# A change to a kernel

A Trainium2 kernel in raw Bass. Each change is traced through the code before it is run; then its result is given, and at the end why.

## The inputs

From the reference program:

~~~python
D_MODEL = 1024
BATCH = 1
SEQ = 2048
DEPTH = 1
CHUNK = 64
SSD_EXPAND = 2
SSD_INNER = SSD_EXPAND * D_MODEL
SSD_HEADDIM = 64
SSD_HEADS = SSD_INNER // SSD_HEADDIM
SSD_GROUPS = 4
SSD_STATE = 128
SSD_CONV = 4
SSD_CONV_DIM = SSD_INNER + 2 * SSD_GROUPS * SSD_STATE
DT_MIN = 0.001
DT_MAX = 0.1
SC_WIDTH = D_MODEL
SC_CONV = 3
N_BRANCHES = 2
_S0 = SSD_INNER
_S1 = _S0 + SSD_CONV_DIM
_S2 = _S1 + SSD_HEADS
_S3 = _S2 + SC_WIDTH
_S4 = _S3 + SC_WIDTH
_S5 = _S4 + SC_WIDTH
IN_DIM = _S5 + N_BRANCHES * D_MODEL
IN_SPLITS = (_S0, _S1, _S2, _S3, _S4, _S5)
N_EXPERTS = 32
TOP_K = 4
EXPERT_FF = D_MODEL
SWIGLU_LIMIT = 7.0
SWIGLU_ALPHA = 1.702
DN_ALPHA = (2.0 * DEPTH) ** 0.25
DN_BETA = (8.0 * DEPTH) ** -0.25
LN_EPS = 1e-5
RMS_EPS = 1e-5
N_ADA = 6
kernel_name = 'hybrid_ssd_shortconv_moe_deepnorm'
_drawn_inputs = setup_inputs
def setup_inputs(seed: int = 0) -> dict:
    key = jax.random.key(seed)
    ks = jax.random.split(key, 26)
    L, D = DEPTH, D_MODEL
    def nrm(k, shape, scale):
        return jax.random.normal(k, shape, jnp.float32) * scale
    dt0 = jnp.exp(jax.random.uniform(ks[7], (L, SSD_HEADS), jnp.float32,
                                     minval=math.log(DT_MIN), maxval=math.log(DT_MAX)))
    return {
        'x': nrm(ks[0], (BATCH, SEQ, D), 1.0),
        'c': nrm(ks[1], (BATCH, D), 1.0),
        'w_ada': nrm(ks[2], (L, D, N_ADA * D), D ** -0.5),
        'b_ada': nrm(ks[3], (L, N_ADA * D), 0.02),
        'w_in': nrm(ks[4], (L, D, IN_DIM), D ** -0.5),
        'conv_ssd_w': nrm(ks[5], (L, SSD_CONV, SSD_CONV_DIM), SSD_CONV ** -0.5),
        'conv_ssd_b': nrm(ks[6], (L, SSD_CONV_DIM), 0.02),
        'dt_bias': dt0 + jnp.log(-jnp.expm1(-dt0)),
        'a_log': jnp.log(jax.random.uniform(ks[8], (L, SSD_HEADS), jnp.float32, minval=1.0, maxval=16.0)),
        'd_skip': 1.0 + nrm(ks[9], (L, SSD_HEADS), 0.02),
        'ssd_norm_w': 1.0 + nrm(ks[10], (L, SSD_INNER), 0.02),
        'w_ssd_out': nrm(ks[11], (L, SSD_INNER, D), DN_BETA * SSD_INNER ** -0.5),
        'conv_short_w': nrm(ks[12], (L, SC_CONV, SC_WIDTH), SC_CONV ** -0.5),
        'w_short_out': nrm(ks[13], (L, SC_WIDTH, D), DN_BETA * SC_WIDTH ** -0.5),
        'b_gate': nrm(ks[14], (L, N_BRANCHES * D), 0.02),
        'w_o': nrm(ks[15], (L, D, D), DN_BETA * D ** -0.5),
        'ln1_g': 1.0 + nrm(ks[16], (L, D), 0.02),
        'ln1_b': nrm(ks[17], (L, D), 0.02),
        'w_router': nrm(ks[18], (L, D, N_EXPERTS), D ** -0.5),
        'b_router': nrm(ks[19], (L, N_EXPERTS), 0.01),
        'w_gu': nrm(ks[20], (L, N_EXPERTS, D, 2 * EXPERT_FF), D ** -0.5),
        'b_gu': nrm(ks[21], (L, N_EXPERTS, 2 * EXPERT_FF), 0.02),
        'w_down': nrm(ks[22], (L, N_EXPERTS, EXPERT_FF, D), DN_BETA * EXPERT_FF ** -0.5),
        'b_down': nrm(ks[23], (L, N_EXPERTS, D), 0.02),
        'ln2_g': 1.0 + nrm(ks[24], (L, D), 0.02),
        'ln2_b': nrm(ks[25], (L, D), 0.02),
    }
def setup_inputs(seed=0):
    import zlib
    import numpy as np
    out = dict(_drawn_inputs(seed))
    spreads = {}
    factors = {'conv_ssd_b': 8.0,
     'd_skip': 25.625,
     'ssd_norm_w': 24.592,
     'b_gate': 8.0,
     'b_router': 4.356,
     'b_gu': 8.0,
     'b_down': 8.0,
     'ln2_g': 8.285,
     'ln2_b': 8.033}
    for name, (base, spread) in spreads.items():
        noise = np.random.default_rng([zlib.crc32(name.encode()), seed]).standard_normal(out[name].shape)
        drawn = base * np.exp(spread * noise) if base else spread * noise
        out[name] = __import__('jax').numpy.asarray(drawn.astype(out[name].dtype))
    for name, factor in factors.items():
        out[name] = (out[name] * factor).astype(out[name].dtype)
    return out
~~~

## The kernel

This version passes the check below. Parts that the changes do not touch are left out, as marked.

~~~python
import math
from contextlib import ExitStack
import concourse.bass as bass
from concourse import mybir
F32 = mybir.dt.float32
F32R = mybir.dt.float32r
I32 = mybir.dt.int32
U32 = mybir.dt.uint32
ALU = mybir.AluOpType
ACT = mybir.ActivationFunctionType
AX = mybir.AxisListType
P = 128
D = 1024
SEQ = 2048
KD = D // P
TT = SEQ // P
INNER = 2 * D
HEADS = 32
HD = 64
GROUPS = 4
HG = HEADS // GROUPS
NSTATE = 128
CONV = 4
# ... lines 24 to 32 left out
BANK = 512
N_Z = INNER // P
N_XBC = (INNER + 2 * GROUPS * NSTATE) // P
# ... lines 36 to 39 left out
ROW_XBC = 0
ROW_Z = ROW_XBC + N_XBC
ROW_Q = ROW_Z + N_Z
ROW_GATE = ROW_Q + N_SC
# ... lines 44 to 48 left out
SH1, SC1 = 0, KD
# ... lines 50 to 53 left out
def wait(eng, sem, value):
    if isinstance(value, int) and value <= 0:
        return
    eng.wait_ge(sem, value)
def apart(eng, S):
    eng.sem_inc(S.passed, 1)
# ... lines 60 to 81 left out
class Chain:
    def __init__(self, eng, sem):
        self.eng, self.sem, self.n, self.k = eng, sem, 0, 0
# ... lines 85 to 92 left out
def stack(ctx, nc, phase):
    def sb(name, shape, dt=F32):
        return ctx.enter_context(nc.sbuf_tensor(f"{phase}_{name}", shape, dt))
    def ps(name, shape, dt=F32):
        return ctx.enter_context(nc.psum_tensor(f"{phase}_ps_{name}", shape, dt))
    return sb, ps
def product(pe, out, lhs, rhs, steps):
    parts = ((0, 0), (0, 1), (1, 0))
    for k in range(steps):
        for n, (a, b) in enumerate(parts):
            last = pe.matmul(out, lhs[a](k), rhs[b](k), start=(k == 0 and n == 0), stop=(k == steps - 1 and n == 2))
    return last
# ... lines 105 to 140 stand in the diff
            b = (g - 1) * self.GROUP + j
            apart(pool, S)
            pool.dma_start(S.ada_d[0:1, b * BANK:(b + 1) * BANK], self.strip(self.bias[g - 1], j)).then_inc(self.row_out, 16)
# ... lines 144 to 153 stand in the diff
        sb, ps = stack(ctx, nc, "nin")
        R = 4
# ... lines 156 to 164 stand in the diff
        st = [sb(f"st{i}", [P, 2, 6]) for i in range(R)]
        mv = [sb(f"mv{i}", [P, 2]) for i in range(R)]
# ... lines 167 to 176 stand in the diff
                                      "bias_zero", "plus_one", "dt_rounded", "dt_split"))
        bgu_in, bgu_plus, bgu_out = sem("nin_bgu_in"), sem("nin_bgu_plus"), sem("nin_bgu_out")
# ... lines 179 to 213 stand in the diff
                pool.memset(S.eps[:], EPS).then_inc(consts, 1)
                pool.wait_ge(consts, 2)
                pool.affine_select(out=S.tri[:], in_=S.ones[:], pattern=[[1, P]], compare_op=ALU.is_ge, fill=0.0,
                                   base=0, channel_multiplier=-1).then_inc(consts, 1)
# ... lines 218 to 229 stand in the diff
                pool.dma_start(S.b_gu_d[:, 0:FF], A["b_gu"][:, 0:FF]).then_inc(bgu_out, 16)
# ... lines 231 to 235 left out
                pool.wait_ge(bias_in, 16 * GROUP * (NG - 1))
                for g in range(1, NG):
                    for j in range(GROUP):
                        if ((g - 1) * GROUP + j) * BANK // D == ADA_SC2:
                            one = S.ones[j * STRIP:j * STRIP + 1, 0:1].to_broadcast([1, BANK])
                            pool.tensor_tensor(M.strip(M.bias[g - 1], j), M.strip(M.bias[g - 1], j), one, ALU.add).then_inc(plus_one, 1)
                M.store(pool, S, 1)
                pool.wait_ge(plus_one, 2)
# ... lines 244 to 270 stand in the diff
                last.then_inc(turned, 1)
# ... lines 272 to 285 stand in the diff
                def root(t):
# ... lines 287 to 306 stand in the diff
                for t in range(TT + 2):
# ... lines 308 to 310 left out
                        act.wait_ge(table, 2)
# ... lines 312 to 321 stand in the diff
            def _(dve):
                def statistics(t):
                    s = t % R
                    dve.wait_ge(x_in[s], 16 * (t // R + 1))
                    for half in range(2):
                        dve.bn_stats(st[s][:, half, :], xt[s][:, half * BANK:(half + 1) * BANK]).then_inc(halves, 1)
# ... lines 328 to 337 left out
                def low(t):
                    dve.wait_ge(rounded, t + 1)
                    cols = slice(t * P, (t + 1) * P)
                    dve.tensor_tensor(h_lo[:, :, cols], ht[t % 2][:], h_hi[:, :, cols].bitcast(F32),
                                      ALU.subtract).then_inc(split, 1)
                columns = psC.rearrange("p m j -> p j m")
                half = GROUP // 2
                def by_block(t):
# ... lines 346 to 353 stand in the diff
                shift, scale = slice(SH1, SH1 + KD), slice(SC1, SC1 + KD)
                dve.tensor_tensor(by_block(S.modT[:, shift]), columns[:, 0:half, :], by_block(b_col[:, shift]), ALU.add).then_inc(table, 1)
                dve.tensor_tensor(by_block(b_col[:, scale]), columns[:, half:GROUP, :], by_block(b_col[:, scale]), ALU.add).then_inc(biased, 1)
                dve.wait_ge(biased, 1)
                dve.tensor_scalar(S.modT[:, scale], b_col[:, scale], 1.0, None, ALU.add).then_inc(table, 1)
                for t in range(TT + 3):
# ... lines 360 to 364 left out
                        low(t - 3)
# ... lines 366 to 373 stand in the diff
    with ExitStack() as ctx:
        sb, ps = stack(ctx, nc, "dec")
        W = TT * HEADS
        bias, alog, loads = S.dt_bias, S.dt_alog, S.dt_in
# ... lines 378 to 380 left out
        e = sb("e", [P, W])
        u = sb("u", [P, W])
        um = sb("um", [P, W])
        zero = sb("zero", [P, W])
# ... lines 385 to 393 stand in the diff
            sem("dec_stored"), sem("dec_tail"))
        heads_done, heads_kept = M.heads_done, M.heads_kept
        def per_tile(t):
            return t[:].rearrange("p (t h) -> p t h", h=HEADS)
# ... lines 398 to 408 stand in the diff
            @block.tensor
            def _(pe):
                steps_of(pe, M, h_hi, h_lo, slice(SEQ - P, SEQ)).then_inc(heads_done, 1)
                for t in range(TT):
# ... lines 413 to 447 stand in the diff
                chain.step(dve.scalar_tensor_tensor(out=av[:], in0=v[:], scalar=-1.0, in1=v[:], op0=ALU.mult, op1=ALU.max))
# ... lines 449 to 460 left out
                dve.scalar_tensor_tensor(out=per_tile(la), in0=per_tile(S.dt), scalar=-1.0,
                                         in1=a[:].unsqueeze(1).to_broadcast([P, TT, HEADS]), op0=ALU.mult,
                                         op1=ALU.mult).then_inc(la_ready, 1)
                dve.wait_ge(sums, 1)
                dve.tensor_copy(S.acum[:], psA[:]).then_inc(la_ready, 1)
# ... lines 466 to 484 stand in the diff
            sp.dma_start(w[:], A["w_in_t"][bass.ds(n * P, P), :].rearrange("p (k m) -> p k m", k=KD)).then_inc(w_in, 16)
        def round_w(act, n, s):
            act.wait_ge(w_in, 16 * n + 16)
            wait(act, done, n - 1)
            act.copy(w_hi[s][:], w[:]).then_inc(w_rounded, 1)
        def split_w(dve, n, s):
            dve.wait_ge(w_rounded, n + 1)
# ... lines 492 to 497 stand in the diff
        sb, ps = stack(ctx, nc, "prj")
        TB = SEQ // BANK
        ob = [sb(f"out{i}", [P, SEQ]) for i in range(2)]
        c_sb = sb("c", [P, SEQ])
        cx = sb("cx", [P, SEQ])
# ... lines 503 to 509 stand in the diff
        zero = sb("zero", [P, D])
# ... lines 511 to 515 left out
        def kinds(eng, xbc, z, short):
# ... lines 517 to 524 left out
            with eng.Fori(0, N_SC // 2) as r:
                for s in range(2):
                    for part in range(2):
                        short(C0 + r * 4 + s * 2 + part, r * 2 + s, s, part)
# ... lines 529 to 539 stand in the diff
                    sp.dma_start(S.parts_d[i * HEADS:(i + 1) * HEADS, :], part).then_inc(parts_out, 16)
                def load(q, s):
                    if not (isinstance(q, int) and 2 * q + s < 2):
                        load_w(sp, 2 * q + s)
                pipeline(sp, N_WHOLE, 2, [(0, load)])
                load_w(sp, N_WHOLE)
            @block.tensor
# ... lines 547 to 552 stand in the diff
                        last = product(pe, psP[s][:, b * BANK:(b + 1) * BANK],
                                       [lambda k, x=x: x[:, k, :] for x in (w_hi[s], w_lo[s])],
                                       [lambda k, x=x: x[:, k, b * BANK:(b + 1) * BANK] for x in (h_hi, h_lo)], KD)
                    last.then_inc(done, 1)
                pipeline(pe, N_WHOLE, 2, [(0, tile)])
# ... lines 558 to 564 stand in the diff
                    wait(act, stored[s], 8 * (ROW_XBC + i - s))
                    act.activation(ob[s][:], psP[s][:], ACT.Identity, bias=cb[:, bass.ds(i, 1)],
                                   scale=cw[:, bass.ds(i * CONV + CONV - 1, 1)]).then_inc(act_part, 1)
                    act.wait_ge(drained, n + 1)
                    act.activation(ob[s][:], ob[s][:], ACT.Silu).then_inc(act_out, 1)
                def z(n, i, s):
                    ahead(n, s)
                    act.wait_ge(stored[s], 8 * (ROW_Z + i - s))
                    act.activation(ob[s][:], psP[s][:], ACT.Silu).then_inc(act_out, 1)
                def short(n, i, s, part):
                    ahead(n, part)
# ... lines 576 to 582 stand in the diff
                act.copy(middle.bitcast(F32R), sums).then_inc(sums_high, 1)
                act.wait_ge(parts_out, 48)
                act.wait_ge(params, 64)
                kinds(act, xbc, z, short)
            @block.vector
# ... lines 588 to 594 stand in the diff
                    chain.item(i, CONV - 2)
                    for shift in range(1, CONV):
                        ins = dve.scalar_tensor_tensor(out=ob[s][:, shift:], in0=psP[s][:, :SEQ - shift],
# ... lines 598 to 609 left out
                def short(n, i, s, part):
                    ahead(n, part)
                    first = N_XBC * (CONV - 2)
# ... lines 613 to 616 left out
                    if part == 1:
                        dve.wait_ge(done, n + 1)
                        dve.tensor_tensor(cx[:], psP[part][:], c_sb[:], ALU.mult).then_inc(drained, 1)
# ... lines 620 to 624 left out
                        for shift in range(1, SCONV):
                            chain.step(dve.scalar_tensor_tensor(out=ob[s][:, shift:], in0=cx[:, :SEQ - shift],
# ... lines 627 to 633 stand in the diff
                dve.wait_ge(sums_high, 2)
                dve.wait_ge(sums_rest, 1)
                dve.tensor_tensor(low, sums, middle, ALU.subtract).then_inc(sums_rest, 1)
# ... lines 637 to 657 left out
def scan_tiles(nc, A, S, sem, sems, h_hi, h_lo, w_hi, w_lo, gb, w_split, done, load_w, round_w, split_w):
    with ExitStack() as ctx:
        sb, ps = stack(ctx, nc, "ssd")
        GT = HG * HD // P
# ... lines 662 to 664 left out
        STEPS = 3 * KD
        PER = BANKS * STEPS // UNITS
        HALF = PER // 2
        NOUT = 3
        HH = HG // 2
        PARTS = 3 * HEADS
# ... lines 671 to 688 left out
        psP = ps("p", [P, 2, BANK])
        psA = ps("acum", [P, HG, P])
# ... lines 691 to 707 left out
        def heads(t, u):
# ... lines 709 to 716 left out
        def bank_rows(B):
            n = B // TB
            row = ROW_Q + n // 3 if is_q(B) else ROW_GATE + n // 3 * 2 + n % 3
# ... lines 720 to 724 left out
        with nc.Block() as block:
            @block.sync
            def _(sp):
                def load_x(u):
                    g, c = place(u)
                    s, cols = u % 2, slice(c * P, (c + 1) * P)
                    wait(sp, turned, u - 1)
                    wait(sp, cs_ready, later(u - 2) if u > 1 else 0)
                    wait(sp, xs_ready, u - 1)
                    apart(sp, S)
                    for dst, row in ((bT[s], ROW_XBC + N_Z + g), (cT[s], ROW_XBC + N_Z + GROUPS + g)):
                        sp.dma_start(dst[:], S.rows_d[row * P:(row + 1) * P, cols]).then_inc(xb_in[s], 16)
                    row = ROW_XBC + g * GT
                    sp.dma_start(xT[s][:], S.rows_d[row * P:(row + GT) * P, cols].rearrange("(a p) t -> p a t", p=P)).then_inc(xb_in[s], 16)
# ... lines 739 to 743 left out
                def load_z(u):
# ... lines 745 to 747 left out
                    row = ROW_Z + g * GT
# ... lines 749 to 772 left out
            def _(pe):
                def bank_step(i):
                    B, k, part = i // STEPS, i % STEPS // 3, i % 3
# ... lines 776 to 807 left out
                def back(u):
# ... lines 809 to 815 left out
                    for h in range(HG):
                        rows, cols = slice(h % 2 * HD, (h % 2 + 1) * HD), slice(h // 2 * P, (h // 2 + 1) * P)
# ... lines 818 to 907 left out
            def _(dve):
                def spread_sums(u, half):
# ... lines 910 to 912 left out
                    first = g * HG + half * HH
# ... lines 914 to 991 left out
def branches(nc, A, S, sem, sems):
    with ExitStack() as ctx:
        sb, ps = stack(ctx, nc, "brn")
        KY, KQ = INNER // P, KD
        ITEMS = KY + KQ
        NU = D // P
        TB = SEQ // BANK
        NRAW, NSQ = 8, 4
# ... lines 1000 to 1006 left out
        HALF = ITEMS // 2
        w = [sb(f"w{c}", [P, HALF, P]) for c in range(2)]
        w_hi = [sb(f"w_hi{i}", [P, ITEMS, P], F32R) for i in range(2)]
        w_lo = [sb(f"w_lo{i}", [P, ITEMS, P], F32R) for i in range(2)]
# ... lines 1011 to 1014 left out
        psA = [ps(f"a{i}", [P, BANK]) for i in range(2)]
        psB = [ps(f"b{i}", [P, BANK]) for i in range(2)]
        psQ = ps("squares", [P, BANK])
        raw_in, w_in, gates_in = sems("brn_raw", NRAW), sems("brn_w", 2), sems("brn_gates", 2)
# ... lines 1019 to 1034 left out
                def load_w(u, n, s, tb):
                    for c in range(2):
                        wait(sp, w_split, 2 * u - 1 + c)
                        apart(sp, S)
                        sp.dma_start(w[c][:], A["w_branch_t"][bass.ds(n * P, P), c * HALF * P:(c + 1) * HALF * P]
                                     .rearrange("p (k m) -> p k m", k=HALF)).then_inc(w_in[c], 16)
# ... lines 1041 to 1045 left out
                def load(u, n, s, tb):
                    load_w(u, n, s, tb)
                    load_gates(u, n, s, tb)
# ... lines 1049 to 1100 left out
                def round_w(u, n, s):
                    wait(act, unit_done, u - 1)
                    for c in range(2):
                        act.wait_ge(w_in[c], 16 * u + 16)
                        act.copy(w_hi[s][:, c * HALF:(c + 1) * HALF, :], w[c][:]).then_inc(w_rounded, 1)
# ... lines 1106 to 1135 left out
                def split_w(u, n, s):
                    for c in range(2):
                        part = slice(c * HALF, (c + 1) * HALF)
                        dve.wait_ge(w_rounded, 2 * u + c + 1)
                        dve.tensor_tensor(w_lo[s][:, part, :], w[c][:], w_hi[s][:, part, :].bitcast(F32), ALU.subtract).then_inc(w_split, 1)
# ... lines 1141 to 1218 left out
        sb, ps = stack(ctx, nc, "mix")
# ... lines 1220 to 1231 left out
        R = 4
        def ring(name, shape, dt=F32):
            return [sb(f"{name}{i}", shape, dt) for i in range(R)]
        xt, r, x1, xn = ring("x", [P, D]), ring("r", [P, D]), ring("x1", [P, D]), ring("xn", [P, D])
# ... lines 1236 to 1239 left out
        psT = ps("t", [P, KD, P])
        psL = ps("logits", [P, BANK])
        par_in, wo_rounded, wo_split = (sem(f"mix_{n}") for n in ("params", "wo_rounded", "wo_split"))
# ... lines 1243 to 1260 left out
                def load_x(t):
                    wait(sp, summed, t - R + 1)
                    apart(sp, S)
                    sp.dma_start(xt[t % R][:], A["x"][t * P:(t + 1) * P, :]).then_inc(x_in[t % R], 16)
# ... lines 1265 to 1457 left out
def route(nc, A, S, sem, sems):
    with ExitStack() as ctx:
        sb, ps = stack(ctx, nc, "rt")
        E = EXPERTS
# ... lines 1462 to 1496 left out
        psR = ps("rank", [P, TT * E])
        psC = ps("count", [P, TT * E])
        psK = ps("tokens", [P, BANK])
        psE = ps("experts", [P, BANK])
# ... lines 1501 to 1620 left out
def experts(nc, A, S, sem, sems):
    with ExitStack() as ctx:
        sb, ps = stack(ctx, nc, "moe")
        F2 = 2 * FF
        KF = FF // P
        NB = 4
        U = 2048
# ... lines 1628 to 1633 left out
        w_hi, w_lo = ([sb(f"{n}{i}", [P, U], F32R) for i in range(NB)] for n in ("w_hi", "w_lo"))
# ... lines 1635 to 1641 left out
        psD = ps("down", [P, D])
        psT = ps("t", [P, KD, P])
# ... lines 1644 to 1891 left out
def combine(nc, A, S, sem, sems, out):
    with ExitStack() as ctx:
        sb, ps = stack(ctx, nc, "fin")
        R = 6
        Y = 4
        B = 4
# ... lines 1898 to 1911 left out
        psT = sums[0:E3, 2 * D:2 * D + SEQ]
# ... lines 1913 to 1918 left out
        with nc.Block() as block:
# ... lines 1920 to 1941 left out
            def _(pe):
# ... lines 1943 to 1947 left out
                for t in range(TT):
# ... lines 1949 to 1952 left out
                    for c in range(D // BANK):
                        cols = slice(c * BANK, (c + 1) * BANK)
                        pe.matmul(psB[t % B][:, cols], alpha[:], S.rows_of(t)[:, cols], start=True, stop=False)
                    pe.wait_ge(gated, t + 1)
                    for c in range(D // BANK):
                        cols = slice(c * BANK, (c + 1) * BANK)
# ... lines 1959 to 1963 left out
                    for c in range(D // BANK):
                        cols = slice(c * BANK, (c + 1) * BANK)
# ... lines 1966 to 1992 left out
            def _(dve):
# ... lines 1994 to 2016 left out
                dve.tensor_scalar(alpha[:], S.ident[:], DN_ALPHA, None, ALU.mult).then_inc(alpha_ready, 1)
# ... lines 2018 to 2022 left out
                dve.tensor_tensor(d_part[low, :], psT[low, :], d_high[low, :].bitcast(F32), ALU.subtract).then_inc(dense_ready, 1)
                dve.wait_ge(bdn_high, 1)
                dve.wait_ge(bdn_gated, 1)
                dve.tensor_tensor(b_part[mid, :], b_dn[mid, :], b_high[mid, :].bitcast(F32), ALU.subtract).then_inc(bdn_ready, 1)
# ... lines 2027 to 2031 left out
def build(nc, A, out):
    with ExitStack() as top:
        in_use = []
        def sem(name):
            in_use.append(nc.alloc_semaphore(name=name))
            return in_use[-1]
# ... lines 2038 to 2041 left out
        def sems(name, n):
            return [sem(f"{name}{i}") for i in range(n)]
        def dram(name, shape, dt=F32):
            return nc.dram_tensor(name, shape, dt).ap()
        S = Shared()
        S.passed = nc.alloc_semaphore(name="passed")
        S.ada_d = dram("ada_scratch", (1, 4 * D))
        S.rows_d = dram("rows_scratch", (N_ROWS * P, SEQ))
        S.acum_d = dram("acum_scratch", (HEADS, SEQ))
        S.parts_d = dram("parts_scratch", (3 * HEADS, SEQ))
        S.y_d = dram("y_scratch", (INNER, SEQ))
        S.mixin_d = dram("mixin_scratch", (D, SEQ))
        S.x1_d = dram("x1_scratch", (SEQ, D))
        S.h2_d = dram("h2_scratch", (SEQ, D))
        S.b_gu_d = dram("b_gu_scratch", (EXPERTS, 2 * FF))
        S.sum_d = dram("sum_scratch", (SEQ + P, D))
        sb, _ = stack(top, nc, "keep")
        S.ident = sb("ident", [P, P])
        S.tri = sb("tri", [P, P])
        S.ones = sb("ones", [P, P])
        S.eps = sb("eps", [P, 1])
        with ExitStack() as ctx:
            sb, _ = stack(ctx, nc, "table")
            S.modT = sb("modT", [P, 2 * KD])
            S.silu_c = sb("silu_c", [P, KD])
# ... lines 2067 to 2069 left out
            S.chunk_decay = sb("chunk_decay", [P, TT * HEADS])
            with ExitStack() as hctx:
                sb, _ = stack(hctx, nc, "h")
# ... lines 2073 to 2087 stand in the diff
        S.logits = sb("logits", [P, TT * EXPERTS])
        S.dense = S.logits
        S.slot_token = sb("slot_token", [P, MOE_COLS], I32)
        S.slot_home = sb("slot_home", [P, MOE_COLS], I32)
        S.slot_prob = sb("slot_prob", [P, MOE_COLS])
        S.expert = sb("expert", [P, MOE_COLS], I32)
        S.fresh = sb("fresh", [P, MOE_COLS], I32)
        S.tiles = sb("tiles", [P, 3], I32)
        with ExitStack() as mctx:
            sb, _ = stack(mctx, nc, "mix")
            S.wo, S.m = [sb(f"wo{i}", [P, D]) for i in range(4)], [sb(f"m{i}", [P, KD, P]) for i in range(2)]
            S.ta, S.mixin_out = [sb(f"out{i}", [P, BANK]) for i in range(2)], sems("brn_stored", 2)
            S.wo_in, S.m_in = sems("mix_wo", 4), sems("mix_in", 2)
            branches(nc, A, S, sem, sems)
            mix_out(nc, A, S, sem, sems)
        sb, _ = stack(top, nc, "keep")
        S.w_gu = [sb(f"w_gu{c}", [P, D * 2 * FF // GU_ROWS]) for c in range(GU_ROWS // P)]
        S.gu_in, S.x1_in = sems("gu_in", len(S.w_gu)), sems("x1_in", len(S.w_gu))
        S.rows_of = lambda t: S.w_gu[t // 4][:, t % 4 * D:(t % 4 + 1) * D]
        route(nc, A, S, sem, sems)
        experts(nc, A, S, sem, sems)
        combine(nc, A, S, sem, sems, out)
        in_use.append(S.passed)
        release_semaphores()
def layouts(i):
# ... lines 2113 to 2116 left out
    w_in = i["w_in"][0]
# ... lines 2118 to 2136 left out
        "w_in_t": col_tiles(w_main),
# ... lines 2138 to 2162 left out
    arrays, A = {}, {}
# ... lines 2164 to 2166 left out
        A[name] = nc.dram_tensor(f"in_{name}", a.shape, mybir.dt.from_np(a.dtype), kind="ExternalInput").ap()
# ... lines 2168 to 2171 left out
~~~

## The check

Each version is built for the chip and then run in the instruction-level simulator with its race detector on. The run must end, and the outputs must be finite and agree with the reference within bounds. A version can fail by a data race, a semaphore race, a deadlock, NaN or inf, wrong values, a read of memory that it has not written, or a refusal by the build. The simulator fills memory that was never written with NaN and refuses most reads of bytes that still belong to an earlier tile.

## Change 1, to the kernel above

~~~diff
--- before.py
+++ after.py
@@ -105,36 +105,23 @@
 class Rows:
     GROUP = 4
     W = GROUP * BANK
+    HALF = W // 2
     STRIP = P // GROUP
-    def __init__(self, ctx, nc, sem, sems):
+    PARTS = 2 * KD
+    def __init__(self, ctx, nc, sem):
         sb, ps = stack(ctx, nc, "mod")
-        self.wa = [sb(f"w{i}", [P, self.W]) for i in range(3)]
         self.bias = [sb(f"bias{g}", [P, BANK]) for g in range(2)]
         self.heads = sb("heads", [HEADS, SEQ])
         self.dt_hi, self.dt_lo = (sb(f"dt_{n}", [P, KD, HEADS], F32R) for n in ("hi", "lo"))
-        self.psR = [ps(f"row{i}", [P, BANK]) for i in range(2)]
-        self.psH = [ps(f"heads{i}", [P, BANK]) for i in range(2)]
-        self.w_in = sems("mod_w", len(self.wa))
+        self.psR = ps("row", [P, BANK])
+        self.psH = ps("heads", [P, BANK])
         self.chunk_done, self.row_added, self.row_out, self.heads_done, self.heads_kept = (
             sem(f"mod_{n}") for n in ("chunk", "row_added", "row_out", "heads_done", "heads_kept"))
     def strip(self, t, j):
         return t[j * self.STRIP:j * self.STRIP + 1, :]
-    def load(self, sp, S, A, i):
-        g, k = i // KD, i % KD
-        wait(sp, self.chunk_done, i - len(self.wa) + 1)
-        apart(sp, S)
-        sp.dma_start(self.wa[i % len(self.wa)][:],
-                     A["w_ada"][k * P:(k + 1) * P, g * self.W:(g + 1) * self.W]).then_inc(self.w_in[i % len(self.wa)], 16)
-    def chunk(self, pe, S, i):
-        g, k = i // KD, i % KD
-        pe.wait_ge(self.w_in[i % len(self.wa)], 16 * (i // len(self.wa) + 1))
-        for j in range(self.GROUP):
-            last = pe.matmul(self.strip(self.psR[g % 2], j), S.silu_c[:, k:k + 1],
-                             self.wa[i % len(self.wa)][:, j * BANK:(j + 1) * BANK], start=k == 0, stop=k == KD - 1)
-        last.then_inc(self.chunk_done, 1)
     def add(self, dve, g):
-        dve.wait_ge(self.chunk_done, (g + 1) * KD)
-        dve.tensor_tensor(self.bias[g - 1][:], self.psR[g % 2][:], self.bias[g - 1][:], ALU.add).then_inc(self.row_added, 1)
+        dve.wait_ge(self.chunk_done, (g + 1) * self.PARTS)
+        dve.tensor_tensor(self.bias[g - 1][:], self.psR[:], self.bias[g - 1][:], ALU.add).then_inc(self.row_added, 1)
     def store(self, pool, S, g):
         pool.wait_ge(self.row_added, g)
         for j in range(self.GROUP):
@@ -144,10 +131,16 @@
         pool.wait_ge(self.row_out, 16 * self.GROUP * g)
 def steps_of(pe, M, h_hi, h_lo, cols, ks=range(KD)):
     b = cols.start // BANK
-    out = M.psH[b % 2][0:HEADS, cols.start - b * BANK:cols.stop - b * BANK]
+    out = M.psH[0:HEADS, cols.start - b * BANK:cols.stop - b * BANK]
     for k in ks:
         for n, (w, h) in enumerate(((M.dt_hi, h_hi), (M.dt_hi, h_lo), (M.dt_lo, h_hi))):
             last = pe.matmul(out, w[:, k, :], h[:, k, cols], start=(k == 0 and n == 0), stop=(k == KD - 1 and n == 2))
+    return last
+def project_bank(pe, S, w_hi, w_lo, h_hi, h_lo, b, ks=range(KD)):
+    cols = slice(b * BANK, (b + 1) * BANK)
+    for k in ks:
+        for n, (w, h) in enumerate(((w_hi, h_hi), (w_hi, h_lo), (w_lo, h_hi))):
+            last = pe.matmul(S.psP0[:, cols], w[:, k, :], h[:, k, cols], start=(k == 0 and n == 0), stop=(k == KD - 1 and n == 2))
     return last
 def front(nc, A, S, sem, sems, M, h_hi, h_lo):
     with ExitStack() as ctx:
@@ -156,9 +149,12 @@
         GROUP = 4
         W = GROUP * BANK
         NG = 6 * D // W
-        NWA = len(M.wa)
+        NWA = 4
         STRIP = P // GROUP
+        PARTS = M.PARTS
         assert W == 2 * D and NG == 3
+        wa = [sb(f"w{i}", [P, M.HALF]) for i in range(NWA)]
+        w_in = sems("nin_w", NWA)
         cT = sb("cT", [P, KD])
         b_col = sb("b_col", [P, 2 * KD])
         xt = [sb(f"x{i}", [P, D]) for i in range(R)]
@@ -167,10 +163,11 @@
         sd = [sb(f"sd{i}", [P, 1]) for i in range(R)]
         rs = [sb(f"rs{i}", [P, 1]) for i in range(R)]
         ht = [sb(f"h{i}", [P, KD, P]) for i in range(2)]
-        kept = sb("kept", [P, BANK])
+        kept = M.bias[1]
         b_up = M.heads[:, FF:2 * FF]
-        psT = [ps(f"t{i}", [P, KD, P]) for i in range(2)]
-        psC = M.psH[1][:, 0:BANK // P * GROUP].rearrange("p (m j) -> p m j", j=GROUP)
+        KH = KD // 2
+        psT = [ps(f"t{i}", [P, KH, P]) for i in range(2)]
+        psC = S.psP0[:, 3 * BANK:3 * BANK + BANK // P * GROUP].rearrange("p (m j) -> p m j", j=GROUP)
         x_in = sems("nin_x", R)
         small_in, col_in, consts, silu_done, first_kept, turned, biased, table, bias_in, bias_zero, plus_one, dt_rounded, dt_split = (
             sem(f"nin_{n}") for n in ("small", "col", "consts", "silu", "first_kept", "turned", "biased", "table", "bias",
@@ -179,35 +176,38 @@
         halves, stats, sqrt_done, inverse, normed, transposed, modulated, rounded, split = (
             sem(f"nin_{n}") for n in ("halves", "stats", "sqrt", "inverse", "normed", "transposed", "modulated", "rounded", "split"))
         def chunks_with(t):
-            return [KD + i for i in range(KD) if i * 3 // 2 == t]
+            return range(PARTS + 2 * t, PARTS + 2 * t + 2)
         with nc.Block() as block:
             @block.sync
             def _(sp):
                 def load_w(i):
-                    M.load(sp, S, A, i)
+                    g, k, half = i // PARTS, i // 2 % KD, i % 2
+                    wait(sp, M.chunk_done, i - NWA + 1)
+                    apart(sp, S)
+                    first = g * W + half * M.HALF
+                    sp.dma_start(wa[i % NWA][:], A["w_ada"][k * P:(k + 1) * P, first:first + M.HALF]).then_inc(w_in[i % NWA], 16)
                 def load_x(t):
-                    wait(sp, transposed, t - R + 1)
+                    wait(sp, transposed, 2 * (t - R + 1))
                     apart(sp, S)
                     sp.dma_start(xt[t % R][:], A["x"][t * P:(t + 1) * P, :]).then_inc(x_in[t % R], 16)
                 sp.dma_start(cT[:], A["cT"]).then_inc(small_in, 16)
-                for i in range(KD):
+                for i in range(PARTS):
                     load_w(i)
                     if i == NWA - 1:
                         sp.dma_start(b_col[:], A["b_adaT"]).then_inc(col_in, 16)
-                    if i == KD - 2:
+                    if i == PARTS - 3:
                         load_x(0)
                 for t in range(1, R):
                     load_x(t)
                 sp.dma_start(S.dt_w, A["w_dt"].rearrange("p (k n) -> p k n", k=KD)).then_inc(S.dt_in, 16)
                 sp.dma_start(S.dt_bias, A["dt_bias"][0].partition_broadcast(P)).then_inc(S.dt_in, 16)
                 sp.dma_start(S.dt_alog, A["a_log"][0].partition_broadcast(P)).then_inc(S.dt_in, 16)
+                sp.dma_start(S.prj_w[:], A["w_in_t"][0:P, :].rearrange("p (k m) -> p k m", k=KD)).then_inc(S.prj_in, 16)
                 for t in range(TT):
+                    if t + R < TT:
+                        load_x(t + R)
                     for i in chunks_with(t):
                         load_w(i)
-                    if t + R < TT:
-                        load_x(t + R)
-                for i in range(2 * KD, 2 * KD + NWA):
-                    load_w(i)
             @block.gpsimd
             def _(pool):
                 pool.memset(S.ones[:], 1.0).then_inc(consts, 1)
@@ -218,12 +218,14 @@
                 pool.affine_select(out=S.ident[:], in_=S.ones[:], pattern=[[1, P]], compare_op=ALU.is_equal, fill=0.0,
                                    base=0, channel_multiplier=-1).then_inc(consts, 1)
                 pool.memset(kept[:], 0.0).then_inc(consts, 1)
-                for part in M.bias:
-                    pool.memset(part[:], 0.0).then_inc(bias_zero, 1)
-                pool.wait_ge(bias_zero, 2)
-                pool.wait_ge(M.chunk_done, KD)
+                pool.memset(M.bias[0][:], 0.0).then_inc(bias_zero, 1)
+                pool.wait_ge(bias_zero, 1)
+                pool.wait_ge(M.chunk_done, PARTS)
                 pool.dma_start(b_up, A["b_gu"][:, FF:2 * FF]).then_inc(bgu_in, 16)
                 for g in range(1, NG):
+                    if g == 2:
+                        pool.wait_ge(turned, 1)
+                        apart(pool, S)
                     for j in range(GROUP):
                         b = g * GROUP + j
                         pool.dma_start(M.strip(M.bias[g - 1], j), A["b_ada"][0:1, b * BANK:(b + 1) * BANK]).then_inc(bias_in, 16)
@@ -244,27 +246,41 @@
                 pool.wait_ge(bgu_out, 32)
             @block.tensor
             def _(pe):
+                def chunk(i):
+                    g, k, half = i // PARTS, i // 2 % KD, i % 2
+                    pe.wait_ge(w_in[i % NWA], 16 * (i // NWA + 1))
+                    if i == PARTS:
+                        pe.wait_ge(first_kept, 1)
+                    if i == 2 * PARTS:
+                        pe.wait_ge(M.row_added, 1)
+                    for j in range(2):
+                        last = pe.matmul(M.strip(M.psR, 2 * half + j), S.silu_c[:, k:k + 1], wa[i % NWA][:, j * BANK:(j + 1) * BANK],
+                                         start=k == 0, stop=k == KD - 1)
+                    last.then_inc(M.chunk_done, 1)
                 def turn(t):
                     pe.wait_ge(normed, t + 1)
-                    wait(pe, modulated, t - 1)
-                    for k in range(KD):
-                        last = pe.transpose(psT[t % 2][:, k, :], xt[t % R][:, k * P:(k + 1) * P], S.ident[:])
-                    last.then_inc(transposed, 1)
+                    for half in range(2):
+                        wait(pe, modulated, 2 * t + half - 1)
+                        for k in range(KH):
+                            m = half * KH + k
+                            last = pe.transpose(psT[half][:, k, :], xt[t % R][:, m * P:(m + 1) * P], S.ident[:])
+                        last.then_inc(transposed, 1)
                 def steps(b, quarter):
                     if quarter == 0:
                         pe.wait_ge(dt_split, 1)
+                        pe.wait_ge(S.w_split, 1)
                         pe.wait_ge(split, 4 * (b + 1))
-                        if b == 2:
-                            pe.wait_ge(M.heads_kept, 1)
-                    last = steps_of(pe, M, h_hi, h_lo, slice(b * BANK, (b + 1) * BANK), range(2 * quarter, 2 * quarter + 2))
+                        wait(pe, M.heads_kept, b)
+                    ks = range(2 * quarter, 2 * quarter + 2)
+                    last = steps_of(pe, M, h_hi, h_lo, slice(b * BANK, (b + 1) * BANK), ks)
                     if quarter == 3:
                         last.then_inc(M.heads_done, 1)
+                    project_bank(pe, S, S.w_hi0, S.w_lo0, h_hi, h_lo, b, ks)
                 pe.wait_ge(consts, 5)
-                for part in M.psR:
-                    pe.matmul(part[:], kept[:, 0:P], kept[:], start=True, stop=True)
+                pe.matmul(M.psR[:], kept[:, 0:P], kept[:], start=True, stop=True)
                 pe.wait_ge(silu_done, 1)
-                for i in range(KD):
-                    M.chunk(pe, S, i)
+                for i in range(PARTS):
+                    chunk(i)
                 pe.wait_ge(first_kept, 1)
                 for m in range(BANK // P):
                     last = pe.matmul(psC[:, m, :], kept[:, m * P:(m + 1) * P], S.ident[:, 0:P:STRIP], start=True, stop=True)
@@ -272,14 +288,14 @@
                 for t in range(TT):
                     turn(t)
                     for i in chunks_with(t):
-                        M.chunk(pe, S, i)
+                        chunk(i)
                     for b in range(3):
                         if 0 <= t - 4 * b - 6 < 4:
                             steps(b, t - 4 * b - 6)
                 steps(2, 2)
                 steps(2, 3)
                 pe.wait_ge(split, TT - 1)
-                pe.wait_ge(M.heads_kept, 2)
+                pe.wait_ge(M.heads_kept, 3)
                 steps_of(pe, M, h_hi, h_lo, slice(3 * BANK, SEQ - P))
             @block.scalar
             def _(act):
@@ -287,20 +303,20 @@
                     act.wait_ge(stats, t + 1)
                     act.activation(sd[t % R][:], mv[t % R][:, 1:2], ACT.Sqrt, bias=S.eps[:]).then_inc(sqrt_done, 1)
                 def modulate(t):
-                    half = t % 2
-                    act.wait_ge(transposed, t + 1)
                     wait(act, split, t - 1)
-                    for k in range(KD):
-                        last = act.activation(ht[half][:, k, :], psT[half][:, k, :], ACT.Identity,
-                                              bias=S.modT[:, SH1 + k:SH1 + k + 1], scale=S.modT[:, SC1 + k:SC1 + k + 1])
-                    last.then_inc(modulated, 1)
-                    act.wait_ge(modulated, t + 1)
-                    act.copy(h_hi[:, :, t * P:(t + 1) * P], ht[half][:]).then_inc(rounded, 1)
+                    for half in range(2):
+                        act.wait_ge(transposed, 2 * t + half + 1)
+                        for k in range(half * KH, (half + 1) * KH):
+                            last = act.activation(ht[t % 2][:, k, :], psT[half][:, k - half * KH, :], ACT.Identity,
+                                                  bias=S.modT[:, SH1 + k:SH1 + k + 1], scale=S.modT[:, SC1 + k:SC1 + k + 1])
+                        last.then_inc(modulated, 1)
+                    act.wait_ge(modulated, 2 * t + 2)
+                    act.copy(h_hi[:, :, t * P:(t + 1) * P], ht[t % 2][:]).then_inc(rounded, 1)
                 def keep_heads(b):
                     act.wait_ge(M.heads_done, b + 1)
                     if b == 2:
                         act.wait_ge(bgu_out, 32)
-                    act.copy(M.heads[:, b * BANK:(b + 1) * BANK], M.psH[b % 2][0:HEADS, :]).then_inc(M.heads_kept, 1)
+                    act.copy(M.heads[:, b * BANK:(b + 1) * BANK], M.psH[0:HEADS, :]).then_inc(M.heads_kept, 1)
                 act.wait_ge(small_in, 16)
                 act.activation(S.silu_c[:], cT[:], ACT.Silu).then_inc(silu_done, 1)
                 act.wait_ge(consts, 5)
@@ -312,10 +328,12 @@
                     if t == 4:
                         act.wait_ge(S.dt_in, 48)
                         act.copy(M.dt_hi[:], S.dt_w).then_inc(dt_rounded, 1)
+                        act.wait_ge(S.prj_in, 16)
+                        act.copy(S.w_hi0[:], S.prj_w[:]).then_inc(S.w_rounded, 1)
                     if t >= 2:
                         modulate(t - 2)
                     for b in range(2):
-                        if t == 4 * b + 12:
+                        if t == 4 * b + 10:
                             keep_heads(b)
                 keep_heads(2)
             @block.vector
@@ -346,8 +364,8 @@
                     return t.rearrange("p (j m) -> p j m", j=half)
                 statistics(0)
                 dve.wait_ge(consts, 5)
-                dve.wait_ge(M.chunk_done, KD)
-                dve.tensor_copy(kept[:], M.psR[0][:]).then_inc(first_kept, 1)
+                dve.wait_ge(M.chunk_done, PARTS)
+                dve.tensor_copy(kept[:], M.psR[:]).then_inc(first_kept, 1)
                 statistics(1)
                 dve.wait_ge(turned, 1)
                 dve.wait_ge(col_in, 16)
@@ -366,8 +384,11 @@
                     if t == 4:
                         dve.wait_ge(dt_rounded, 1)
                         dve.tensor_tensor(M.dt_lo[:], S.dt_w, M.dt_hi[:].bitcast(F32), ALU.subtract).then_inc(dt_split, 1)
-                    if t == 14:
+                        dve.wait_ge(S.w_rounded, 1)
+                        dve.tensor_tensor(S.w_lo0[:], S.prj_w[:], S.w_hi0[:].bitcast(F32), ALU.subtract).then_inc(S.w_split, 1)
+                    if t == 9:
                         dve.wait_ge(bias_in, 16 * GROUP * (NG - 1))
+                        dve.wait_ge(plus_one, 2)
                         M.add(dve, 1)
                 dve.wait_ge(split, TT)
 def decay(nc, A, S, sem, sems, M, h_hi, h_lo):
@@ -385,9 +406,9 @@
         ln = sb("ln", [P, W])
         la = sb("la", [P, W])
         acT = M.heads
-        psA, psE = M.psH
-        psD = psA
-        psAT = ps("acumT", [HEADS, SEQ])
+        psA, psE = ps("a", [P, BANK]), ps("e", [P, BANK])
+        psD = M.psH
+        psAT = (M.psH, M.psR)
         dt_done, link, exp_a, exp_v, ln_u, la_ready, sums, turned, copied, stored, tail = (
             sem("dec_dt"), sem("dec_link"), sem("dec_exp_a"),
             sem("dec_exp_v"), sem("dec_ln"), sem("dec_la"), sem("dec_sums"), sem("dec_turned"), sem("dec_copied"),
@@ -398,11 +419,7 @@
         with nc.Block() as block:
             @block.sync
             def _(sp):
-                apart(sp, S)
-                sp.dma_start(S.prj_w[:], A["w_in_t"][0:P, :].rearrange("p (k m) -> p k m", k=KD)).then_inc(S.prj_in, 16)
-                for i in range(2 * KD + len(M.wa), 3 * KD):
-                    M.load(sp, S, A, i)
-                sp.wait_ge(copied, 1)
+                sp.wait_ge(copied, 4)
                 apart(sp, S)
                 sp.dma_start(S.acum_d, acT[:]).then_inc(stored, 16)
                 sp.wait_ge(stored, 16)
@@ -413,35 +430,40 @@
                     pe.wait_ge(heads_kept, t * P // BANK + 1)
                     last = pe.transpose(psD[:, t * HEADS:(t + 1) * HEADS], acT[:, t * P:(t + 1) * P], S.ident[0:HEADS, 0:HEADS])
                 last.then_inc(dt_done, 1)
-                for i in range(2 * KD, 3 * KD):
-                    M.chunk(pe, S, i)
+                project_bank(pe, S, S.w_hi0, S.w_lo0, h_hi, h_lo, 3, range(4))
                 pe.wait_ge(la_ready, 1)
                 pe.matmul(psA[:], S.tri[:], la[:], start=True, stop=True)
                 pe.matmul(psE[:], S.ones[:], la[:], start=True, stop=True).then_inc(sums, 1)
-                for t in range(TT):
-                    last = pe.matmul(psAT[:, t * P:(t + 1) * P], la[:, t * HEADS:(t + 1) * HEADS], S.tri[:],
-                                     start=True, stop=True)
-                last.then_inc(turned, 1)
+                pe.wait_ge(M.row_added, 2)
+                for b in range(4):
+                    wait(pe, copied, b - 1)
+                    for t in range(4 * b, 4 * b + 4):
+                        last = pe.matmul(psAT[b % 2][0:HEADS, t % 4 * P:(t % 4 + 1) * P], la[:, t * HEADS:(t + 1) * HEADS], S.tri[:],
+                                         start=True, stop=True)
+                    last.then_inc(turned, 1)
             @block.scalar
             def _(act):
                 act.wait_ge(loads, 48)
                 act.activation(a[:], alog, ACT.Exp).then_inc(exp_a, 1)
                 act.wait_ge(heads_done, 4)
-                act.copy(acT[:, 3 * BANK:SEQ], M.psH[1][0:HEADS, :]).then_inc(heads_kept, 1)
+                act.copy(acT[:, 3 * BANK:SEQ], M.psH[0:HEADS, :]).then_inc(heads_kept, 1)
                 act.wait_ge(link, 2)
                 act.activation(e[:], av[:], ACT.Exp, scale=-1.0).then_inc(exp_v, 1)
                 act.wait_ge(link, 3)
                 act.activation(ln[:], u[:], ACT.Ln).then_inc(ln_u, 1)
                 act.wait_ge(sums, 1)
                 act.activation(S.chunk_decay[:], psE[:], ACT.Exp).then_inc(tail, 1)
+                for b in range(4):
+                    act.wait_ge(turned, b + 1)
+                    act.copy(acT[:, b * BANK:(b + 1) * BANK], psAT[b % 2][0:HEADS, :]).then_inc(copied, 1)
                 act.wait_ge(link, 12)
                 act.activation(S.decay[:], v[:], ACT.Exp).then_inc(tail, 1)
-                act.wait_ge(turned, 1)
-                act.copy(acT[:], psAT[:]).then_inc(copied, 1)
                 act.wait_ge(tail, 2)
+                act.wait_ge(copied, 4)
             @block.vector
             def _(dve):
                 chain = Chain(dve, link)
+                M.add(dve, 2)
                 dve.wait_ge(loads, 48)
                 dve.wait_ge(dt_done, 1)
                 chain.step(dve.tensor_tensor(per_tile(v), per_tile(psD), bias.unsqueeze(1).to_broadcast([P, TT, HEADS]), ALU.add))
@@ -466,19 +488,19 @@
                 dve.wait_ge(la_ready, 2)
                 dve.wait_ge(tail, 1)
                 chain.step(dve.tensor_tensor(v[:], psE[:], S.acum[:], ALU.subtract))
-                M.add(dve, 2)
             @block.gpsimd
             def _(pool):
                 M.store(pool, S, 2)
-def project(nc, A, S, sem, sems, h_hi, h_lo):
+def project(nc, A, S, sem, sems, h_hi, h_lo, first_psum):
     with ExitStack() as ctx:
         sb, _ = stack(ctx, nc, "prj")
         TB = SEQ // BANK
         w, w_in = S.prj_w, S.prj_in
-        w_hi = [sb(f"w_hi{i}", [P, KD, P], F32R) for i in range(2)]
-        w_lo = [sb(f"w_lo{i}", [P, KD, P], F32R) for i in range(2)]
+        w_hi = [S.w_hi0, sb("w_hi1", [P, KD, P], F32R)]
+        w_lo = [S.w_lo0, sb("w_lo1", [P, KD, P], F32R)]
         gb = sb("gate_b", [P, N_GATE])
-        params, w_rounded, w_split, done = sem("prj_params"), sem("prj_w_rounded"), sem("prj_w_split"), sem("prj_done")
+        w_rounded, w_split = S.w_rounded, S.w_split
+        params, done = sem("prj_params"), sem("prj_done")
         def load_w(sp, n):
             wait(sp, w_split, n)
             apart(sp, S)
@@ -492,6 +514,7 @@
             wait(dve, done, n - 1)
             dve.tensor_tensor(w_lo[s][:], w[:], w_hi[s][:].bitcast(F32), ALU.subtract).then_inc(w_split, 1)
         whole_tiles(nc, A, S, sem, sems, h_hi, h_lo, w_hi, w_lo, gb, params, w_split, done, load_w, round_w, split_w)
+        first_psum.close()
         scan_tiles(nc, A, S, sem, sems, h_hi, h_lo, w_hi, w_lo, gb, w_split, done, load_w, round_w, split_w)
 def whole_tiles(nc, A, S, sem, sems, h_hi, h_lo, w_hi, w_lo, gb, params, w_split, done, load_w, round_w, split_w):
     with ExitStack() as ctx:
@@ -503,7 +526,7 @@
         cw = sb("conv_w", [P, N_XBC * CONV])
         cb = sb("conv_b", [P, N_XBC])
         sw = sb("short_w", [P, N_SC * SCONV])
-        psP = [ps(f"p{i}", [P, SEQ]) for i in range(2)]
+        psP = [S.psP0, ps("p1", [P, SEQ])]
         stored = sems("prj_stored", 2)
         filled, act_out, act_part, drained, link = (
             sem("prj_filled"), sem("prj_act_out"), sem("prj_act_part"), sem("prj_drained"), sem("prj_link"))
@@ -529,11 +552,10 @@
         with nc.Block() as block:
             @block.sync
             def _(sp):
-                apart(sp, S)
+                load_w(sp, 1)
                 for dst, name in ((cw, "conv_w"), (cb, "conv_b"), (sw, "short_w"), (gb, "b_gateT")):
                     sp.dma_start(dst[:], A[name]).then_inc(params, 16)
                 sp.dma_start(sums, S.acum_d).then_inc(sums_in, 16)
-                load_w(sp, 1)
                 for i, part in enumerate((high, middle, low)):
                     sp.wait_ge((sums_high, sums_high, sums_rest)[i], (1, 2, 2)[i])
                     apart(sp, S)
@@ -547,6 +569,9 @@
             def _(pe):
                 def tile(q, s):
                     n = 2 * q + s
+                    if isinstance(q, int) and n == 0:
+                        project_bank(pe, S, w_hi[0], w_lo[0], h_hi, h_lo, 3, range(4, KD)).then_inc(done, 1)
+                        return
                     pe.wait_ge(w_split, n + 1)
                     wait(pe, drained, n - 1)
                     for b in range(TB):
@@ -558,7 +583,8 @@
             @block.scalar
             def _(act):
                 def ahead(n, s):
-                    round_w(act, n + 1, 1 - s)
+                    if not (isinstance(n, int) and n == 0):
+                        round_w(act, n + 1, 1 - s)
                     act.wait_ge(done, n + 1)
                 def xbc(n, i, s):
                     ahead(n, s)
@@ -576,7 +602,7 @@
                     if part == 0:
                         act.wait_ge(drained, n)
                         act.copy(c_sb[:], psP[part][:]).then_inc(act_part, 1)
-                round_w(act, 0, 0)
+                round_w(act, 1, 1)
                 act.wait_ge(sums_in, 16)
                 act.copy(high.bitcast(F32R), sums).then_inc(sums_high, 1)
                 act.wait_ge(sums_rest, 1)
@@ -588,7 +614,8 @@
             def _(dve):
                 chain = Chain(dve, link)
                 def ahead(n, s):
-                    split_w(dve, n + 1, 1 - s)
+                    if not (isinstance(n, int) and n == 0):
+                        split_w(dve, n + 1, 1 - s)
                 def xbc(n, i, s):
                     ahead(n, s)
                     dve.wait_ge(act_part, i + 1)
@@ -627,7 +654,7 @@
                                                                 scalar=sw[:, bass.ds(i * SCONV + SCONV - 1 - shift, 1)],
                                                                 in1=ob[s][:, shift:], op0=ALU.mult, op1=ALU.add))
                         chain.end()
-                split_w(dve, 0, 0)
+                split_w(dve, 1, 1)
                 dve.wait_ge(params, 64)
                 dve.wait_ge(sums_high, 1)
                 dve.tensor_tensor(sums, sums, high, ALU.subtract).then_inc(sums_rest, 1)
@@ -2073,15 +2100,20 @@
                 h_hi = sb("hi", [P, KD, SEQ], F32R)
                 h_lo = sb("lo", [P, KD, SEQ], F32R)
                 S.prj_w, S.prj_in = sb("w_in", [P, KD, P]), sem("prj_w")
+                S.w_hi0, S.w_lo0 = sb("w_hi0", [P, KD, P], F32R), sb("w_lo0", [P, KD, P], F32R)
+                S.w_rounded, S.w_split = sem("prj_w_rounded"), sem("prj_w_split")
+                first_psum = hctx.enter_context(ExitStack())
+                _, ps = stack(first_psum, nc, "prj")
+                S.psP0 = ps("p0", [P, SEQ])
                 n, parts = KD * HEADS, "p (k n) -> p k n"
                 S.dt_w = S.chunk_decay[:, 0:n].rearrange(parts, k=KD)
                 S.dt_bias, S.dt_alog = S.chunk_decay[:, n:n + HEADS], S.chunk_decay[:, n + HEADS:n + 2 * HEADS]
                 S.dt_in = sem("dt_in")
                 with ExitStack() as dctx:
-                    M = Rows(dctx, nc, sem, sems)
+                    M = Rows(dctx, nc, sem)
                     front(nc, A, S, sem, sems, M, h_hi, h_lo)
                     decay(nc, A, S, sem, sems, M, h_hi, h_lo)
-                project(nc, A, S, sem, sems, h_hi, h_lo)
+                project(nc, A, S, sem, sems, h_hi, h_lo, first_psum)
         release_semaphores()
         sb, _ = stack(top, nc, "keep")
         S.probs = sb("probs", [P, TT * TOPK])
~~~

### Trace

1. Hunks in order, without judgement.
 - Rows: weight tiles leave; `psR` and `psH` each fall from two PSUM banks to one; `PARTS = 16`. `steps_of` always uses `M.psH`; `project_bank` is new and writes `S.psP0`.
 - front setup: four `wa` tiles of [128, 1024], semaphores `nin_w`; `kept = M.bias[1]`; `psT` halves become one bank each; `psC` moves into bank 3 of `psP0`.
 - front sync and pool: half chunks 0..47, `load_x` waits on `2 * (t - R + 1)`, `prj_w` loaded early, bias strips of g=2 wait for `turned`.
 - front tensor, scalar, vector: `chunk`, two-half `turn`, `steps` with `project_bank`, `w_hi0`/`w_lo0` made at t=4, `keep_heads` at t=10 and 14, `M.add(dve, 1)` at t=9.
 - decay: own `psA`, `psE`; `psD = M.psH`; `psAT = (M.psH, M.psR)`; all of group 2 already multiplied in front; the turned sums are copied in four pieces; `M.add(dve, 2)` comes first.
 - project, whole_tiles: `w_hi[0]`, `w_lo[0]`, `psP0` are shared, tile 0 finishes with k 4..7 of bank 3; `first_psum.close()` before the scan.
 - build: the new tensors and semaphores.

2. PSUM space. front: `psP0` 4 banks, `psR` 1, `psH` 1, `psT` 2 x 4 x 128 x 4 B = 2 banks; total 8. decay: 4 + 1 + 1 + `psA`, `psE` = 8. whole_tiles: `p0` 4 + `p1` 4 = 8. All fit exactly.

3. SBUF space. front loses 3 x 8 KiB of weights and a 2 KiB `kept`, and gains 4 x 4 KiB plus 2 x 4 KiB for `w_hi0` and `w_lo0`. That is no growth, so no sum is needed.

4. Is `kept` as `M.bias[1]` safe? The memset raises `consts` to 5, PE waits for 5 and zeroes `psR`, DVE copies `psR` into `kept` after `chunk_done` 16, PE reads it after `first_kept`, and `last.then_inc(turned, 1)` follows. Pool has `pool.wait_ge(turned, 1)` before the g=2 DMAs. The rows other than 0, 32, 64, 96 keep zeros from the zeroing matmul, so `add` over all 128 rows reads finite data. Closed by the `turned` wait.

5. Is `psR` reused too early? Chunk 16 waits for `first_kept` 1, chunk 32 for `row_added` 1. Each strip lies in its own quadrant, and the Trainium skill on PSUM states that a start flag clears a bank by the written quadrants, so halves 0 and 1 do not clear each other. Closed.

6. Can chunk 32 deadlock? It is reached at t=8 on PE after `turn(8)`. `M.add(dve, 1)` needs `chunk_done` 32 (chunks up to 31, t=7), `bias_in` 128 and `plus_one` 2; pool issues both plus-one adds before `M.store`. The DVE pass t=9 calls `low(6)`, which needs `rounded` 7, from `modulate(6)` at ACT t=8, fed by `turn(6)`. On sync, `load_w(32)` comes after `load_x(12)`, which waits for `transposed` 18, that is `turn(8)`, ahead of chunk 32. The printed lines show no cycle; lines 360 to 364 are left out.

7. `turn` counts: t=0 waits on -1 and 0, so nothing; t=9 waits on 17 and 18, the two halves of `modulate(8)`, at ACT t=10 and ahead of `keep_heads(0)`. The last trip, t=15, waits on 29 and 30. Each half of `psT` is free when written.

8. `steps` and the single `psH` in front. Bank 0 runs at PE t=6..9, `heads_done` 1; ACT t=10 copies, `heads_kept` 1. Bank 1 at t=10 waits on 1; bank 2 at t=14 waits on 2, given at ACT t=14 after `modulate(12)`. The tail `steps_of(pe, M, h_hi, h_lo, slice(3 * BANK, SEQ - P))` waits for `heads_kept` 3, then writes `psH[0:32, 0:384]`. Front closes. The semaphore stands at 3 when decay starts, and `psH` then holds uncopied heads of bank 3.

9. decay, PE start. `steps_of(... slice(SEQ - P, SEQ)).then_inc(heads_done, 1)` fills `psH[0:32, 384:512]` and brings `heads_done` to 4. ACT then does `act.wait_ge(heads_done, 4)` and `act.copy(acT[:, 3 * BANK:SEQ], M.psH[0:HEADS, :]).then_inc(heads_kept, 1)`, reading all 512 columns of rows 0..31.

10. What does PE do next? The loop has `pe.wait_ge(heads_kept, t * P // BANK + 1)` and `last = pe.transpose(psD[:, t * HEADS:(t + 1) * HEADS], ...)`, with `psD = M.psH`. At t=0 the wait is for 1; at t=4 for 2; at t=8 for 3; at t=12 for 4. `heads_kept` is already 3, so t=0..11 pass without the ACT copy. They write `psH[:, 0:384]` on all 128 partitions, the same bank and rows 0..31 that ACT is about to read or is reading.

11. Is there a wait that closes it? The four lines between the sync block and the loop are printed: the decorator, `def _(pe)`, the `steps_of` call and the `for`. By the hunk numbering (old 398..408, then 413) nothing stands between them. The wait on 4 at t=12 comes after twelve writes. ACT's wait orders its read after the `steps_of` matmuls only, not before the transposes. Before the change `psD` was `psH[0]` and bank 3 lay in `psH[1]`, so the count sufficed; merging the two banks took that separation away. The Trainium skill on PSUM names a TensorE write with a ScalarE read of one bank and quadrant as a collision that the hardware does not arbitrate. The question is thus followed to a failure.

12. Remaining decay places. `psAT[0]` in `psH` is written after `la_ready` 1, which follows the DVE reads of `psD`; `psAT[1]` in `psR` waits for `row_added` 2; pieces 2 and 3 wait on `copied` 1 and 2. `psP0` bank 3 held `psC`, read in the earlier block. These close.

13. project. Bank 3 of tile 0 starts with k 0..3 in decay and continues with k 4..7, `start` only at k=0; nothing printed writes that bank between them. `done` then reaches 1. `round_w(act, 1, 1)` waits for `w_in` 32, given by `load_w(sp, 1)` after `w_split` 1. It closes. `first_psum.close()` comes after the inner stack has left.

14. Weighing. The unordered pair in decay, transposes 0..11 into `psH` against ACT's copy of `psH`, exists on every schedule, since no semaphore links the copy to those writes. Overwritten heads would also give wrong values, but the access conflict is met first, during the run, by the race detector. The forecast is a data race on the `psH` bank.

Verdict before the run: it fails with a data race (chance of passing: 4 in 100).

### Result

The version failed with a data race.

~~~text
PsumBankConflict: PSUM bank conflict (core 0): Activation READ(mod_ps_heads) and the earlier PE WRITE(mod_ps_heads) both use PSUM bank 5, partitions 0-31, and nothing orders them: the earlier instruction is PE instruction #433 and engine Activation is only synchronized with PE instructions through #421.
Prior Instruction I-1335 :  PE Matmult wait:S[mod_heads_kept]>=3 out=[dt.float32@mod_ps_heads_set+352:[[512, 128], [1, 32]]] in=[dt.float32@keep_ident_set:[[128, 32], [1, 32]], dt.float32@mod_heads_set+1408:[[2048, 32], [1, 128]]] start_tensor_calc=True stop_tensor_calc=True is_transpose=True tile_size=(32, 128) tile_position=(0, 0) 
Current Instruction I-1383 : ACT TensorCopy wait:S[mod_heads_done]>=4 out=[dt.float32@mod_heads_set+1536:[[2048, 32], [1, 512]]] in=[dt.float32@mod_ps_heads_set:[[512, 32], [1, 512]]]  update:S[mod_heads_kept]++1
~~~

## Trying a fix

Steps 10 and 11 found it. The prior instruction's output offset 352 in `mod_ps_heads` is 11 x 32, and its wait is `heads_kept` 3, so it is transpose t=11; PE #433 is 12 past #421, the last one ACT knows. `psD` needs a bank that ACT's copy does not read.

~~~diff
--- before.py
+++ after.py
@@ -408,5 +408,5 @@
         acT = M.heads
         psA, psE = ps("a", [P, BANK]), ps("e", [P, BANK])
-        psD = M.psH
+        psD = psA
         psAT = (M.psH, M.psR)
         dt_done, link, exp_a, exp_v, ln_u, la_ready, sums, turned, copied, stored, tail = (
~~~

The transposes now fill decay's own bank `a`, as `psD = psA` shared one bank before the change. The `psA` matmul follows `la_ready` 1, after the DVE reads. PE passes `heads_kept` 4 at t=12, so `psAT[0]` in `psH` is written after ACT's copy. No space or count changes: PSUM stays at eight banks. The main risk is a second fault in the carried-over tile 0 or in left-out lines of the projection. Chance of passing: 84 in 100.

The patched version passed the check.

The check reported no race in the patched version and no second fault behind the first; the patched version was not run on a chip. The patch cures the fault and gives up no overlap and no PSUM space. It restores only the line `psD = psA`. A wait for `heads_kept` 4 before the first transpose would also order the pair, but would hold transposes 0 to 11 behind ACT's copy.

## Why change 1 failed

The rule is in the message, and the Trainium skill on PSUM agrees: two engines on one bank and quadrant must be ordered, whichever columns they touch. Before the change `psD` was `psH[0]` and bank 3's heads sat in `psH[1]`, so the same waits were enough. A run on the chip is at risk as well: for accesses that overlap in time the page reports `PSUM_COLLISION` and wrong data, and transposes that run first destroy heads not yet copied.

The trace in hindsight. Steps 8 to 11 decided it, and they hold. Step 6 rested partly on left-out lines 360 to 364; the patched version, which keeps the same front block, ran to the end without a deadlock. The closings in steps 12 and 13 on `psAT`, the half-finished bank 3 of `psP0` and tile 0 are borne out in the simulator by the patched version, which keeps those lines, with one exception: there `psD` no longer shares `psH` with `psAT[0]`, so the `la_ready` wait is tested on the reuse of `psA` instead. Step 14's wrong values were not seen, since the checker stopped at the conflict.

To carry over. When two PSUM banks are merged into one, recheck each counting wait between engines that relied on the separation: here a count already reached in an earlier block let PE overwrite the bank before ACT's copy.
